# Transformer block with linear recurrence, retention and a product-key expert layer

A Trainium2 kernel in Tile, and a series of changes to it. Each change is traced through the code, then its result is given.

The kernel mixes 512 tokens through a recurrent path and a retention path, then applies an expert layer with 128 groups of 128 experts. The fp32 operands of `mm3` are cut into a high and a low F32R part, mostly by `split`, and `mm3` sums three products in PSUM. `s_stage` computes activations for each group; groups below `SPILL` go to DRAM in `gd`, and the others stay in a ring of SBUF tiles kept in `Gs`. The closing loop walks `order`: for each row `j` the vector engine multiplies the activations by a weight table cut from `wd`, and the tensor engine accumulates the product with `v` into `outs`. The last 128 tokens are served by a generator, `gen`, started before this loop and stepped inside it; tile slots and the tracked reads and writes order the engines.

## The inputs

The reference program's inputs, by name, type and shape:

~~~text
x: float32 [1, 512, 1024]
c: float32 [1, 1024]
ctx: float32 [1, 256, 1024]
c_ctx: float32 [1024]
mod_w: float32 [1, 1024, 6144]
mod_b: float32 [1, 6144]
norm1_g: float32 [1, 1024]
norm2_g: float32 [1, 1024]
w_in: float32 [1, 1024, 7168]
ret_decay: float32 [1, 2, 4]
conv_w: float32 [1, 4, 1024]
conv_b: float32 [1, 1024]
lru_wa: float32 [1, 2, 8, 128, 128]
lru_ba: float32 [1, 2, 1024]
lru_wx: float32 [1, 2, 8, 128, 128]
lru_bx: float32 [1, 2, 1024]
lru_lambda: float32 [1, 2, 1024]
w_ret_out: float32 [1, 1024, 1024]
w_lru_out: float32 [1, 1024, 1024]
w_out: float32 [1, 1024, 1024]
peer_wq: float32 [1, 1024, 1024]
peer_keys: float32 [1, 8, 2, 128, 64]
peer_u: float32 [1, 16384, 1024]
peer_v: float32 [1, 16384, 1024]
final_g: float32 [1024]
~~~

## The kernel

This version passes the check below. Parts that the changes do not touch are left out, as marked.

~~~python
import math
from contextlib import ExitStack
import numpy as np
import concourse.bass as bass
import concourse.tile as tile
from concourse import mybir
from concourse._compat import with_exitstack
from concourse.masks import make_identity
F32 = mybir.dt.float32
F32R = mybir.dt.float32r
F16 = mybir.dt.float16
I32 = mybir.dt.int32
U32 = mybir.dt.uint32
AF = mybir.ActivationFunctionType
OP = mybir.AluOpType
AX = mybir.AxisListType
PSUM = bass.MemoryType.PSUM
D = 1024
KT = 8
NX = 512
NC_ = 256
NT = NX + NC_
EPS = 1e-6
H = 8
TOPK = 16
ROWLEN = [16, 8, 5, 4, 3, 2, 2, 2] + [1] * 8
STARTS = [sum(ROWLEN[:a]) for a in range(16)]
NCAND = sum(ROWLEN)
COLS = {}
# ... lines 30 to 34 left out
NCOLS = _n
DT = 384
SPILL, RING = 57, 9
GFIRST, GSTEPS, SSTEPS = 10, 252, 124
AHEAD = 2
NROW = 4
TORD = (0, 1, 3, 2)
HG = 4
WG = 16
NG_ = DT // WG
WI = 8
@with_exitstack
def block_kernel(ctx: ExitStack, tc: tile.TileContext, A):
    nc = tc.nc
    V, S, PE, G, SY = nc.vector, nc.scalar, nc.tensor, nc.gpsimd, nc.sync
    def f(ap):
        return ap.bitcast(F32)
    def split(hi, lo, src):
        S.activation(hi, src, AF.Copy)
        V.tensor_tensor(lo, src, f(hi), op=OP.subtract)
    def mm3(out, wh, wl, xh, xl, start, stop):
        PE.matmul(out, wh, xh, start=start, stop=False)
        PE.matmul(out, wh, xl, start=False, stop=False)
        PE.matmul(out, wl, xh, start=False, stop=stop)
    const = ctx.enter_context(tc.tile_pool(name="const", bufs=1, reuse_waits="tile"))
    hp = ctx.enter_context(tc.tile_pool(name="hp", bufs=1, reuse_waits="tile"))
    dram = ctx.enter_context(tc.tile_pool(name="dram", bufs=1, space=bass.MemoryType.DRAM))
    front = ExitStack()
    wst = ctx.enter_context(tc.tile_pool(name="wst", bufs=2, reuse_waits="tile"))
    wsp = ctx.enter_context(tc.tile_pool(name="wsp", bufs=4, reuse_waits="tile"))
    psa = ExitStack()
    psA = psa.enter_context(tc.tile_pool(name="psA", bufs=3, space=PSUM, reuse_waits="tile"))
    def psum(cols=512, name="ps"):
        if cols > 512:
            return psA.tile([128, 1024], F32, name=name, tag="ps2")
        return psA.tile([128, 512], F32, name=name, tag="ps1", bufs=2)
    def load_split(src, st, sp):
        n, m = src.shape[1:]
        w = st.tile([128, n, m], F32, name="w", tag="w")
        SY.dma_start(w, src)
        wh = sp.tile([128, n, m], F32R, name="wh", tag="wh")
        wl = sp.tile([128, n, m], F32R, name="wl", tag="wl")
        split(wh, wl, w)
        return wh, wl
# ... lines 79 to 90 left out
    def prefetch(n):
        while plan and len(ahead) < n:
            ahead.append(load_split(plan.pop(0), wst, wsp))
    def wtile():
        prefetch(1)
        w = ahead.pop(0)
        prefetch(AHEAD)
        return w
    cols = const.tile([128, NCOLS], F32, name="cols")
    SY.dma_start(cols, A["cols"])
    def col(name, i=0, n=1):
        o, w = COLS[name]
        return cols[:, o + i:o + i + n]
    ident = const.tile([128, 128], F32, name="ident")
    make_identity(nc, ident)
    onesf = const.tile([128, 128], F32, name="onesf")
    V.memset(onesf, 1.0)
    mean256 = const.tile([128, 128], F32, name="mean256")
    S.activation(mean256, onesf, AF.Copy, scale=1.0 / 256)
    scol = const.tile([128, KT, 2], F32, name="scol")
# ... lines 111 to 114 left out
    mod1 = const.tile([128, KT, 2, 2], F32, name="mod1")
    modb1 = const.tile([128, KT, 2], F32, name="modb1")
    V.tensor_copy(modb1, col("mod_b", 0, 16).rearrange("p (q k) -> p k q", q=2))
    mod2 = const.tile([128, 32], F32, name="mod2")
    scal1 = const.tile([128, KT, 2], F32, name="scal1")
    hh = hp.tile([128, KT, NX], F32R, name="hh", tag="hh")
    hl = hp.tile([128, KT, NX], F32R, name="hl", tag="hl")
    mid = front.enter_context(tc.tile_pool(name="mid", bufs=1, reuse_waits="tile"))
    hcp = ExitStack()
    hc_ = hcp.enter_context(tc.tile_pool(name="hc", bufs=1, reuse_waits="tile"))
    ch = hc_.tile([128, KT, NC_], F32R, name="ch")
    cl = hc_.tile([128, KT, NC_], F32R, name="cl")
    sstk = ExitStack()
    st = sstk.enter_context(tc.tile_pool(name="start", bufs=1, reuse_waits="tile"))
    c2 = st.tile([2, D], F32, name="c2")
    SY.dma_start(c2, A["c2"])
    t2 = st.tile([2, D], F32, name="t2", tag="mscr")
# ... lines 132 to 134 left out
    sel = st.tile([2, 2, 128], F32, name="sel")
    V.tensor_copy(sel, ident[:2, :2].unsqueeze(2).to_broadcast([2, 2, 128]))
    m1 = mid.tile([128, 2, 2 * D], F32, name="m1")
# ... lines 138 to 143 left out
    xT = mid.tile([128, KT, NX], F32, name="xT", tag="m0")
    for k in range(0, KT, 4):
        SY.dma_start(xT[:, k:k + 4], A["xT"][:, k:k + 4])
    rstd = st.tile([128, NT], F32, name="rstd")
    def inv_rms(src, o, n):
        ps = psum(n if n == NX else D, name="ps_ss")
        ssq = st.tile([128, NX], F32, name="ssq")
        S.activation(ssq[:, :n], src[:, 0], AF.Square)
        for k in range(1, KT):
            sq = st.tile([128, NX], F32, name="sq", bufs=2)
# ... lines 154 to 160 left out
    def mod_load(k):
        if k < NROW:
            mw = st.tile([128, KT, 256], F32, name="mw", bufs=2)
            SY.dma_start(mw, A["mod_a"][k])
        else:
            mw = st.tile([128, 2, D], F32, name="mwc", bufs=4)
            SY.dma_start(mw, A["mod_c"][k - NROW])
        return mw
    def mod_rows1(k, mw, pr):
        for q in range(KT):
            PE.matmul(pr[:2, :256], scol[:, q], mw[:, q], start=q == 0, stop=q == KT - 1)
        row = st.tile([2, 256], F32, name="row", bufs=2)
        S.activation(row, pr[:2, :256], AF.Copy)
        for p in range(2):
            t = PE.transpose(pr[:, 256 + 2 * p:258 + 2 * p], row[:, 128 * p:128 * p + 128], ident[:2, :2])
        m = mod1[:, k]
        V.tensor_tensor(m, pr[:, 256:260].rearrange("p (q s) -> p q s", q=2), modb1[:, k].unsqueeze(2).to_broadcast([128, 2, 2]), op=OP.add)
        V.scalar_tensor_tensor(scal1[:, k], m[:, 1], 1.0, col("n1g", k).to_broadcast([128, 2]), op0=OP.add, op1=OP.mult)
        return t
    def mod_dots(k, mw, s):
        m = mod1[:, k]
        for p in range(2):
            scr = st.tile([128, D], F32, name="mscr")
            V.scalar_tensor_tensor(scr, mw[:, p], 1.0, crow[:, s], op0=OP.mult, op1=OP.mult, accum_out=m[:, p, s:s + 1])
        V.tensor_tensor(m[:, :, s], m[:, :, s], modb1[:, k], op=OP.add)
        V.scalar_tensor_tensor(scal1[:, k, s:s + 1], m[:, 1, s:s + 1], 1.0, col("n1g", k), op0=OP.add, op1=OP.mult)
    def normed(src, n, s, k, h_, l_):
        xn = st.tile([128, NX], F32, name="xn", bufs=2)
        shift = mod1[:, k, 0, s:s + 1]
        V.scalar_tensor_tensor(xn[:, :n], src[:, k], scal1[:, k, s:s + 1], rstd[:, s * NX:s * NX + n], op0=OP.mult, op1=OP.mult)
        S.activation(h_[:, k], xn[:, :n], AF.Identity, bias=shift)
        V.scalar_tensor_tensor(l_[:, k], xn[:, :n], shift, f(h_[:, k]), op0=OP.add, op1=OP.subtract)
    inv_rms(xT, 0, NX)
    KORD = (0, 4, 1, 2, 5, 6, 3, 7)
# ... lines 195 to 211 left out
    spin = const.tile([128, 24], F32, name="spin")
    V.tensor_copy(spin[:, 0:16], col("lam", 0, 16))
    SY.dma_start(spin[:, 16:24], A["rd"].to_broadcast([128, 8]))
    sp = const.tile([128, 24], F32, name="sp")
    sp_w = const.tile([128, 24], F32, name="sp_w")
    sp_z = const.tile([128, 24], F32, name="sp_z")
    sp_q = const.tile([128, 24], F32, name="sp_q")
# ... lines 219 to 231 left out
    sp4 = const.tile([128, 16], F32, name="sp4")
    V.tensor_scalar(sp4, sp[:, 0:16], 4.0, None, op0=OP.mult)
    nsp4 = const.tile([128, 16], F32, name="nsp4")
    V.tensor_scalar(nsp4, sp[:, 0:16], -4.0, None, op0=OP.mult)
    hb = const.tile([128, 32], F32, name="hb")
    V.tensor_scalar(hb, col("ba", 0, 32), 0.5, None, op0=OP.mult)
    epsc = const.tile([128, 1], F32, name="epsc")
    V.memset(epsc, EPS)
    lgam = const.tile([128, 8], F32, name="lgam")
    V.tensor_scalar(lgam, sp[:, 16:24], -1.0, None, op0=OP.mult)
    nlgam = sp[:, 16:24]
    lg768 = const.tile([128, 4], F32, name="lg768")
# ... lines 244 to 251 left out
    eg = front.enter_context(tc.tile_pool(name="eg", bufs=1, reuse_waits="tile", side="right"))
    lru = mid.tile([128, KT, NX], F32, name="lru", tag="m0")
    ret = mid.tile([128, KT, NX], F32, name="ret", tag="m1")
    def proj_ctx(out, wh, wl):
        for k in range(KT):
            mm3(out[:, NX:NT], wh[:, k], wl[:, k], ch[:, k], cl[:, k], k == 0, k == KT - 1)
    def proj(out, wh, wl, xh=None, xl=None, ctx_too=False):
        xh, xl = (hh, hl) if xh is None else (xh, xl)
        for k in range(KT):
            mm3(out[:, :NX], wh[:, k], wl[:, k], xh[:, k], xl[:, k], k == 0, k == KT - 1)
        if ctx_too:
            proj_ctx(out, wh, wl)
    def lru_in(c, pu, pp):
        u = lp.tile([128, NT], F32, name="u")
# ... lines 266 to 273 left out
        uh = lp.tile([128, NT], F32R, name="uh")
        ul = lp.tile([128, NT], F32R, name="ul")
        split(uh, ul, u)
        x5 = lp.tile([128, NX], F32, name="x5", tag="q")
        S.activation(x5, pp, AF.Copy)
        g5 = lp.tile([128, NX], F32, name="g5")
# ... lines 280 to 285 left out
    def lru_scan(c, u, uh, ul, g5):
        gwh, gwl = wtile()
        roots = lp.tile([128, 2, NT], F32, name="roots")
        decays, ins = [], []
        for d in range(2):
            gates = []
            for q in range(2):
# ... lines 293 to 295 left out
                gt = roots[:, d] if q == 0 else lp.tile([128, NT], F32, name="gi", bufs=2)
# ... lines 297 to 300 left out
            a = lp.tile([128, NT], F32, name="a", bufs=2)
            q = lp.tile([128, NT], F32, name="q")
# ... lines 303 to 321 left out
    def rope_split(hi, lo, p, scale=1.0):
        x = rp.tile([128, NX], F32, name="rx", tag="P", bufs=2)
        t = rp.tile([128, NX], F32, name="rt", bufs=1)
        S.activation(x, p[:, :NX], AF.Copy, scale=scale)
        for a in (0, 64):
            b = 64 - a
            V.tensor_tensor(t[a:a + 64], x[b:b + 64], ssin[b:b + 64], op=OP.mult)
        V.tensor_tensor(x, x, cos, op=OP.mult)
        V.tensor_tensor(x, x, t, op=OP.add)
        split(hi, lo, x)
    def head(h):
        sx = rp.tile([128, 896], F32, name="sx")
        sc = rp.tile([128, 640], F32, name="sc")
        def distance(n, base):
            t = rp.tile([128, n], F32, name="dist", tag="rt", bufs=1)
            G.iota(t, pattern=[[1, n]], base=base, channel_multiplier=-1, allow_small_or_imprecise_dtypes=True)
            return t
# ... lines 339 to 341 left out
        t1 = rp.tile([128, 128], F32, name="dt1", tag="P", bufs=2)
        t2 = rp.tile([128, 128], F32, name="dt2", tag="P", bufs=2)
# ... lines 344 to 349 left out
        for i in (0, 320):
            t1 = rp.tile([128, 320], F32, name="dt1", tag="P", bufs=2)
# ... lines 352 to 356 left out
        kh = rp.tile([128, NT], F32R, name="kh")
        kl = rp.tile([128, NT], F32R, name="kl")
        rope_split(kh[:, :NX], kl[:, :NX], pk)
        split(kh[:, NX:], kl[:, NX:], pk[:, NX:NT])
        qh = rp.tile([128, NX], F32R, name="qh")
        ql = rp.tile([128, NX], F32R, name="ql")
        rope_split(qh, ql, pq, 128.0 ** -0.5)
        yield
        vh = rp.tile([128, 6, 256], F32R, name="vh")
        vl = rp.tile([128, 6, 256], F32R, name="vl")
        wv = [wtile() for i in range(2)]
        for t2 in range(3):
# ... lines 369 to 375 left out
            vm = rp.tile([128, 2], F32, name="vm", bufs=2)
# ... lines 377 to 384 left out
        for j in range(6):
            pS = psum(name="pS")
            mm3(pS, kh[:, 128 * j:128 * j + 128], kl[:, 128 * j:128 * j + 128], qh, ql, True, True)
            P = rp.tile([128, NX], F32, name="P", bufs=2)
# ... lines 389 to 393 left out
            Ph = rp.tile([128, NX], F32R, name="Ph", bufs=2)
            Pl = rp.tile([128, NX], F32R, name="Pl", bufs=2)
# ... lines 396 to 401 left out
        for m in range(2):
            sq = rp.tile([128, NX], F32, name="osq", tag="P", bufs=2)
# ... lines 404 to 407 left out
        def gated(m):
            pp = psum(name="p3")
            proj(pp, *wtile())
            g3 = rp.tile([128, NX], F32, name="g3", tag="P", bufs=2)
            S.activation(g3, pp, AF.Tanh, scale=0.5)
            V.scalar_tensor_tensor(g3, g3, 1.0, pp, op0=OP.add, op1=OP.mult)
            return g3
# ... lines 415 to 417 left out
        mean = rp.tile([128, NX], F32, name="mean", tag="rt", bufs=1)
# ... lines 419 to 421 left out
        for m, tag in enumerate(("qh", "ql")):
            d.append(rp.tile([128, NX], F32, name=f"d{m}", tag=tag))
# ... lines 424 to 429 left out
    def gate_tanh(c, g, pool=None):
        pg = psum(D if pool is None else NX, name="pgm")
        proj(pg, *wtile())
        gates[c, g] = (pool or eg).tile([128, NX], F32, name=f"t{g}", tag=f"t{g + 1}" if pool else f"t{c}{g}")
        S.activation(gates[c, g], pg[:, :NX], AF.Tanh, scale=0.5)
    with ExitStack() as es:
        lps = ExitStack()
        lp = lps.enter_context(tc.tile_pool(name="lp", bufs=1, reuse_waits="tile", side="right"))
        rp = es.enter_context(tc.tile_pool(name="rp", bufs=1, reuse_waits="tile"))
        cos = rp.tile([128, NX], F32, name="cos")
        ssin = rp.tile([128, NX], F32, name="ssin")
        SY.dma_start(cos, A["cos"])
        SY.dma_start(ssin, A["ssin"])
        for h in range(4):
            hd = head(h)
            next(hd)
            if h == 0:
# ... lines 447 to 449 left out
                proj_ctx(pk, *first[2])
            else:
                pu, pp, pk, pq = psum(NT, name="pu"), psum(name="p5"), psum(NT, name="pk"), psum(name="pq")
                proj(pu, *wtile(), ctx_too=True)
                proj(pp, *wtile())
                li = lru_in(2 * h, pu, pp)
                proj(pk, *wtile(), ctx_too=True)
                proj(pq, *wtile())
            hd.send((pk, pq))
            lru_scan(2 * h, *li)
            next(hd)
            pu, pp = psum(NT, name="pu"), psum(name="p5")
            proj(pu, *wtile(), ctx_too=True)
            proj(pp, *wtile())
            li = lru_in(2 * h + 1, pu, pp)
            next(hd)
            lru_scan(2 * h + 1, *li)
            if h == 3:
                lps.close()
                lm = front.enter_context(tc.tile_pool(name="lm", bufs=1, reuse_waits="tile", side="right"))
                lruh = lm.tile([128, KT, NX], F32R, name="lruh")
                lrul = lm.tile([128, KT, NX], F32R, name="lrul")
                for c in range(KT):
                    split(lruh[:, c], lrul[:, c], lru[:, c])
            next(hd)
            if h == 3:
                for c, g in early:
                    gate_tanh(c, g)
            next(hd, None)
    hcp.close()
    g1c, sh2, sc2, g2c = (mod2[:, 8 * i:8 * i + 8] for i in range(4))
    scal2 = const.tile([128, KT], F32, name="scal2")
    x1d = dram.tile([128, 4, D], F32, name="x1d")
    with ExitStack() as es:
        mg = es.enter_context(tc.tile_pool(name="mg", bufs=2, reuse_waits="tile"))
        modb = mg.tile([128, 4, D], F32, name="modb", tag="x1", bufs=1)
        scrow = modb[:, 0]
        SY.dma_start(scrow, A["c_row"].to_broadcast([128, D]))
        def silu_row():
            t = modb[:, 1]
            S.activation(t, scrow, AF.Tanh, scale=0.5)
            V.tensor_scalar(t, t, 1.0, 0.5, op0=OP.add, op1=OP.mult)
            V.tensor_tensor(scrow, scrow, t, op=OP.mult)
        def mod_rows(j0):
            for j in range(j0, j0 + 4):
                mw = modb[:, 1 + j % 3]
                SY.dma_start(mw, A["mod_t"][j])
                V.scalar_tensor_tensor(mw, mw, 1.0, scrow, op0=OP.mult, op1=OP.mult, accum_out=mod2[:, j:j + 1])
        silu_row()
        reth = mg.tile([128, KT, NX], F32R, name="reth", bufs=1)
        retl = mg.tile([128, KT, NX], F32R, name="retl", bufs=1)
        for c in range(KT):
            split(reth[:, c], retl[:, c], ret[:, c])
        yh = mid.tile([128, KT, NX], F32R, name="yh", tag="m0")
        yl = mid.tile([128, KT, NX], F32R, name="yl", tag="m1")
        for c in range(KT):
            for g, (sh_, sl_) in ((1, (lruh, lrul)), (0, (reth, retl))):
                if (c, g) not in early:
                    gate_tanh(c, g, mg)
                t = gates[c, g]
                pm = psum(name="pmm")
# ... lines 511 to 513 left out
            V.tensor_tensor(t1, t1, t2, op=OP.add)
            V.tensor_scalar(t1, t1, 0.5, None, op0=OP.mult)
            split(yh[:, c], yl[:, c], t1)
            if c < 4:
                mod_rows(8 * c)
# ... lines 519 to 521 left out
        psa.close()
        psS = ctx.enter_context(tc.tile_pool(name="psS", bufs=2, space=PSUM, reuse_waits="tile"))
        psw = ExitStack()
        psW = psw.enter_context(tc.tile_pool(name="psW", bufs=1, space=PSUM, reuse_waits="tile"))
        def ps_of(name, pool):
            if pool is psS:
                return psS.tile([128, 512], F32, name=name, tag="pS")
            return psW.tile([128, 512], F32, name=name, tag="pps", bufs=2)
        wo = []
        for q, (pool, th, tl) in enumerate(((lm, "lruh", "lrul"), (mg, "reth", "retl"))):
            wo.append([pool.tile([128, 4, KT, 128], F32R, name=f"wo{t}", tag=t, bufs=1) for t in (th, tl)])
            for c in range(4):
                w = wst.tile([128, KT, 128], F32, name="w", tag="w")
                SY.dma_start(w, A["w_out"][4 * q + c])
                split(wo[q][0][:, c], wo[q][1][:, c], w)
        x1 = mg.tile([128, KT, NX], F32, name="x1", tag="x1", bufs=1)
        h2h = hp.tile([128, KT, NX], F32R, name="h2h", tag="hh")
        h2l = hp.tile([128, KT, NX], F32R, name="h2l", tag="hl")
        HN = NX // 2
        for hf in range(2):
            if hf:
                wqs = [load_split(A["wq"][i], wst, wsp) for i in range(HG)]
            tk = slice(HN * hf, HN * hf + HN)
            ps = ps_of("ps_ss2", psW)
            for c in range(KT):
                pm = ps_of("pout", psS)
                wh, wl = (t[:, c % 4] for t in wo[c // 4])
                for k in range(KT):
                    mm3(pm[:, :HN], wh[:, k], wl[:, k], yh[:, k, tk], yl[:, k, tk], k == 0, k == KT - 1)
                xc = mg.tile([128, HN], F32, name="xc")
                SY.dma_start(xc, A["xT"][:, c, tk])
                V.scalar_tensor_tensor(x1[:, c, tk], pm[:, :HN], g1c[:, c:c + 1], xc, op0=OP.mult, op1=OP.add)
                sq = mg.tile([128, HN], F32, name="sq2", tag="t1") if c else mg.tile([128, HN], F32, name="ssq", bufs=1)
                S.activation(sq, x1[:, c, tk], AF.Square)
                if c == 0:
                    ssq = sq
                else:
                    V.tensor_tensor(ssq, ssq, sq, op=OP.add)
            PE.matmul(ps[:, :HN], onesf, ssq, start=True, stop=True)
            rstd = mg.tile([128, HN], F32, name="rstd2", bufs=1)
            V.tensor_scalar(rstd, ps[:, :HN], 1.0 / D, EPS, op0=OP.mult, op1=OP.add)
            S.activation(rstd, rstd, AF.Sqrt)
            V.reciprocal(rstd, rstd)
            for c in range(KT):
                t1 = mg.tile([128, HN], F32, name="t1")
                V.scalar_tensor_tensor(t1, x1[:, c, tk], scal2[:, c:c + 1], rstd, op0=OP.mult, op1=OP.mult)
                S.activation(h2h[:, c, tk], t1, AF.Identity, bias=sh2[:, c:c + 1])
                V.scalar_tensor_tensor(h2l[:, c, tk], t1, sh2[:, c:c + 1], f(h2h[:, c, tk]), op0=OP.add, op1=OP.subtract)
            for c in range(KT):
                pt = ps_of("ptok", psW)
                for q in range(2):
                    PE.transpose(pt[:, 128 * q:128 * q + 128], x1[:, c, HN * hf + 128 * q:HN * hf + 128 * q + 128], ident)
                xt = mg.tile([128, 2, 128], F32, name="xt", tag="xt")
                S.activation(xt, pt[:, :HN].rearrange("p (t n) -> p t n", t=2), AF.Copy)
                SY.dma_start(x1d[:, 2 * hf:2 * hf + 2, 128 * c:128 * c + 128], xt)
    front.close()
    LOW = -3.0e38
    ndt = DT // 128
    pb = ctx.enter_context(tc.tile_pool(name="pb", bufs=1, reuse_waits="tile"))
    wd = dram.tile([128, NG_, 128, WG], F32, name="wd")
    def top16(vals, idx, src, scr):
        V.max(vals[:, 0:8], src)
        V.max_index(idx[:, 0:8], vals[:, 0:8], src)
        V.match_replace(scr, vals[:, 0:8], src, LOW)
        V.max(vals[:, 8:16], scr)
        V.max_index(idx[:, 8:16], vals[:, 8:16], scr)
    def top_keys(pool, lists, s, h):
        vals, idx = lists
        for p in range(2):
            scr = pool.tile([128, 128], F32, name="tscr", bufs=2)
            top16(vals[:, h, p], idx[:, h, p], s[:, p], scr)
    def top_pairs(pool, lists, **big):
        vals, idx = lists
        cand = pool.tile([128, H, NCAND], F32, name="cand")
        for a in range(8):
            V.tensor_tensor(cand[:, :, STARTS[a]:STARTS[a] + ROWLEN[a]], vals[:, :, 1, :ROWLEN[a]],
                            vals[:, :, 0, a:a + 1].to_broadcast([128, H, ROWLEN[a]]), op=OP.add)
        V.tensor_tensor(cand[:, :, 42:50], vals[:, :, 0, 8:16], vals[:, :, 1, 0:1].to_broadcast([128, H, 8]), op=OP.add)
        top = pool.tile([128, H, 16], F32, name="top")
        ci = pool.tile([128, H, 16], U32, name="ci")
        for h in range(H):
            scr = pool.tile([128, NCAND], F32, name="cscr", bufs=2)
            top16(top[:, h], ci[:, h], cand[:, h], scr)
        g = pool.tile([128, H, 16], F32, name="g", bufs=2)
        V.tensor_tensor(g, top, top[:, :, 0:1].to_broadcast([128, H, 16]), op=OP.subtract)
        S.activation(g, g, AF.Exp)
        gs = pool.tile([128, H], F32, name="gs")
        V.tensor_reduce(gs, g, axis=AX.X, op=OP.add)
        V.reciprocal(gs, gs)
        gk = pool.tile([128, 16, H], F32, name="gk", bufs=2)
        V.tensor_tensor(gk.rearrange("p k h -> p h k"), g, gs.unsqueeze(2).to_broadcast([128, H, 16]), op=OP.mult)
        lst = pool.tile([128, 2, 16, H], F16, name="lst")
        V.tensor_copy(lst.rearrange("p q m h -> p h q m"), idx)
        dif = pool.tile([128, 2, 16, H], F16, name="dif")
        V.tensor_copy(dif[:, :, 0], lst[:, :, 0])
        V.tensor_tensor(dif[:, :, 1:], lst[:, :, 1:], lst[:, :, :15], op=OP.subtract)
        cf = pool.tile([128, 16, H], F16, name="cf")
        V.tensor_copy(cf.rearrange("p k h -> p h k"), ci)
        e1 = pool.tile([128, 16, H], F32, name="e1", bufs=2)
        e2 = pool.tile([128, 16, H], F32, name="e2", bufs=2)
        def total(out, prod, w):
            n = w // 2
            while n > 1:
                V.tensor_tensor(prod[:, :n], prod[:, :n], prod[:, n:2 * n], op=OP.add)
                n //= 2
            V.tensor_tensor(out, prod[:, 0], prod[:, 1], op=OP.add)
        for k0, w in ((0, 8), (8, 16)):
            def at(x, n):
                return x[:, :n].unsqueeze(2).to_broadcast([128, n, 8, H])
            def work(name, n, bufs=1):
                return pool.tile([128, 16, 8, H], F16, name=name, **(big or dict(bufs=bufs)))[:, :n]
            ck = cf[:, k0:k0 + 8]
            mask, prod = work("mask", w), work("prod", w, 2)
            V.tensor_tensor(mask, ck.unsqueeze(1).to_broadcast([128, w, 8, H]), at(starts, w), op=OP.is_ge)
            V.tensor_tensor(prod, mask, at(dif[:, 0], w), op=OP.mult)
            total(e1[:, k0:k0 + 8], prod, w)
            prod = work("prod", 8, 2)
            V.tensor_tensor(prod, mask[:, :8], at(nlens, 8), op=OP.mult)
            b = pool.tile([128, 8, H], F16, name="b", bufs=2)
# ... lines 641 to 644 left out
            mask, prod = work("mask", w), work("prod", w, 2)
            V.tensor_tensor(mask, b.unsqueeze(1).to_broadcast([128, w, 8, H]), at(ranks, w), op=OP.is_ge)
            V.tensor_tensor(prod, mask, at(dif[:, 1], w), op=OP.mult)
            total(e2[:, k0:k0 + 8], prod, w)
        return gk, e1, e2
    ranks = pb.tile([128, 16, H], F16, name="ranks")
    starts = pb.tile([128, 16, H], F16, name="starts")
    nlens = pb.tile([128, 16, H], F16, name="nlens")
    for m in range(16):
        G.memset(ranks[:, m], float(m))
        G.memset(starts[:, m], float(STARTS[m]))
        G.memset(nlens[:, m], -float(ROWLEN[m - 1]) if m else 0.0)
    def key_lists(pool, t):
        return pool.tile([128, H, 2, 16], F32, name=f"vals{t}"), pool.tile([128, H, 2, 16], U32, name=f"idx{t}")
    sd = dram.tile([128, H, 2, 128], F32, name="sd")
    acc = pb.tile([128, D], F32, name="acc")
    fgr = pb.tile([128, D], F32, name="fgr")
    SY.dma_start(fgr, A["fg"].to_broadcast([128, D]))
    g2r = pb.tile([128, D], F32, name="g2r")
    for n in range(2):
        pg = psS.tile([128, 512], F32, name="pg2", tag="pS")
        for c in range(4):
            dg = pb.tile([128, 128], F32, name="dg")
            V.tensor_scalar(dg, ident, g2c[:, 4 * n + c:4 * n + c + 1], None, op0=OP.mult)
            PE.matmul(pg[:, 128 * c:128 * c + 128], onesf, dg, start=True, stop=True)
        S.activation(g2r[:, 512 * n:512 * n + 512], pg, AF.Copy)
    gd = dram.tile([128, SPILL, DT], F32, name="gd")
    Gs = {}
    def s_stage(j):
        ps = psS.tile([128, 512], F32, name="pS")
        uh, ul = load_split(A["uT"][j], wst, wsp)
        for k in range(KT):
            mm3(ps[:, :DT], uh[:, k], ul[:, k], h2h[:, k, :DT], h2l[:, k, :DT], k == 0, k == KT - 1)
        gt = pb.tile([128, DT], F32, name="gt", bufs=RING)
        S.activation(gt, ps[:, :DT], AF.Gelu_apprx_tanh)
        if j < SPILL:
            SY.dma_start(gd[:, j], gt)
        else:
            Gs[j] = gt
    s_next = 0
    def s_more(n=1):
        nonlocal s_next
        for _ in range(n):
            if s_next < 128:
                s_stage(s_next)
                s_next += 1
    gpx = ExitStack()
    gp = gpx.enter_context(tc.tile_pool(name="gp", bufs=1, reuse_waits="tile"))
    act = gp.tile([128, 128], F32, name="act")
    gg = gp.tile([128, 128], F32, name="gg")
    ei = gp.tile([128, 128], I32, name="ei")
    h2t = gp.tile([128, D], F32, name="h2t")
    def gather_prep(pool):
        lists = key_lists(pool, ndt)
        for h in range(H):
            s = pool.tile([128, 2, 128], F32, name="sc", bufs=4)
            SY.dma_start(s, sd[:, h])
            top_keys(pool, lists, s, h)
        g, e1, e2 = top_pairs(pool, lists)
        ef = pool.tile([128, H, 16], F32, name="ef")
        V.scalar_tensor_tensor(ef, e1, 128.0, e2, op0=OP.mult, op1=OP.add)
        V.tensor_copy(ei, ef.rearrange("p a b -> p (a b)"))
        S.activation(gg, g.rearrange("p a b -> p (a b)"), AF.Copy)
        for n in range(2):
            pt = psW.tile([128, 512], F32, name="pt", tag="pq", bufs=4)
# ... lines 710 to 714 left out
    def gather_rows():
        for j in range(128):
            row = gp.tile([128, D], F32, name="row", bufs=4)
# ... lines 718 to 723 left out
        for j in range(128):
            row = gp.tile([128, D], F32, name="row", bufs=4)
# ... lines 726 to 732 left out
    with ExitStack() as es:
        p1 = es.enter_context(tc.tile_pool(name="p1", bufs=1, reuse_waits="tile"))
        lists = [key_lists(p1, t) for t in range(ndt)]
        kw = p1.tile([128, H, 256], F32, name="kw", tag="stg", bufs=2)
        SY.dma_start(kw, A["keys"].rearrange("h p k -> p h k"))
        HN = NX // 2
        for h0 in range(0, H, HG):
            ws = [load_split(A["wq"][h0 + i], wst, wsp) for i in range(HG)] if h0 else wqs
            s_more(1)
            pqs = [psW.tile([128, 512], F32, name="ppq", tag="pq", bufs=4) for _ in range(HG)]
            for hf in range(2):
# ... lines 744 to 747 left out
                for i, pq in enumerate(pqs):
                    h = h0 + i
                    q = p1.tile([128, HN], F32, name="pqf", tag="ohB", bufs=2)
                    S.activation(q, pq[:, HN * hf:HN * hf + HN], AF.Copy)
                    pS = psW.tile([128, 512], F32, name="pps", bufs=2)
                    for tt in range(2):
                        t = 2 * hf + tt
                        PE.matmul(pS[:, 256 * tt:256 * tt + 256], q[:, 128 * tt:128 * tt + 128], kw[:, h], start=True, stop=True)
                        s = p1.tile([128, 2, 128], F32, name="sc", bufs=4)
# ... lines 757 to 761 left out
        iof = p1.tile([128, 128], F32, name="iof")
        G.iota(iof, pattern=[[1, 128]], base=0, channel_multiplier=0, allow_small_or_imprecise_dtypes=True)
        iota = p1.tile([128, 128, 2], F16, name="iota")
        V.tensor_copy(iota, iof.unsqueeze(2).to_broadcast([128, 128, 2]))
        iota8 = iota.unsqueeze(1).to_broadcast([128, 8, 128, 2])
        SC = 2.0 ** 14
        slots = gslot = done = 0
        gen = None
        for t in TORD:
# ... lines 771 to 776 left out
            for src in (e1, e2, g):
                pt = psW.tile([128, 512], F32, name="pt", tag="pq", bufs=4)
                PE.transpose(pt[:, :128], src.rearrange("p a b -> p (a b)"), ident)
                tr.append(pt)
            e1T = p1.tile([128, 128], F16, name="e1T")
            e2T = p1.tile([128, 128], F16, name="e2T")
            ghT = p1.tile([128, 128], F16, name="ghT")
            glT = p1.tile([128, 128], F16, name="glT")
# ... lines 785 to 788 left out
            for tg in range(128 // WG):
                stg = p1.tile([128, 128, WG], F32, name="stg", bufs=2)
                for t0 in range(0, WG, 16):
                    o = tg * WG + t0
                    B = p1.tile([128, 8, 128, 2], F16, name="ohB", bufs=2)
                    Ah = p1.tile([128, 8, 128, 2], F16, name="ohAh", bufs=2)
                    Al = p1.tile([128, 8, 128, 2], F16, name="ohAl", bufs=2)
                    def tok(x):
                        return x[:, o:o + 16].rearrange("p (g i) -> p g i", i=2).unsqueeze(2).to_broadcast([128, 8, 128, 2])
# ... lines 798 to 801 left out
                    for q in range(4):
                        pw = psW.tile([128, 4, 128], F32, name="pw", tag="pq", bufs=4)
                        for i in range(4):
                            x = 4 * q + i
                            xg, xi = divmod(x, 2)
                            PE.matmul(pw[:, i], B[:, xg, :, xi], Ah[:, xg, :, xi], start=True, stop=False)
                            PE.matmul(pw[:, i], B[:, xg, :, xi], Al[:, xg, :, xi], start=False, stop=True)
                        S.activation(stg[:, :, t0 + 4 * q:t0 + 4 * q + 4], pw.rearrange("p t i -> p i t"), AF.Copy, scale=1.0 / SC)
                    slots += 1
                    s_more((SPILL + RING - 1) * slots // NG_ - s_next)
                SY.dma_start(wd[:, t * (128 // WG) + tg], stg)
                if gen:
                    gslot += 1
                    with tc.issue_after(paced.ins):
                        while done < GFIRST * gslot // (8 * (ndt - TORD.index(ndt))):
                            done += 1
                            next(gen)
    psw.close()
    psO = ctx.enter_context(tc.tile_pool(name="psO", bufs=1, space=PSUM, reuse_waits="tile"))
    ph = gpx.enter_context(tc.tile_pool(name="ph", bufs=1, reuse_waits="tile"))
    outs = [psO.tile([128, D], F32, name=f"po{t}") for t in range(ndt)]
    def finish(t, src, xt):
        xo = gp.tile([128, D], F32, name="xo", tag="row", bufs=4)
        ss = gp.tile([128, 2], F32, name="ss", bufs=4)
        hs = [slice(512 * n, 512 * n + 512) for n in range(2)]
        for n, o in enumerate(hs):
            V.tensor_tensor(xo[:, o], src[:, o], g2r[:, o], op=OP.mult)
            V.tensor_tensor(xo[:, o], xo[:, o], xt[:, o], op=OP.add)
            S.activation(xt[:, o], xo[:, o], AF.Square, accum_out=ss[:, n:n + 1])
        V.tensor_tensor(ss[:, 0:1], ss[:, 0:1], ss[:, 1:2], op=OP.add)
        S.activation(ss[:, 0:1], ss[:, 0:1], AF.Sqrt, scale=1.0 / D, bias=epsc)
        V.reciprocal(ss[:, 0:1], ss[:, 0:1])
        for o in hs:
            V.scalar_tensor_tensor(xo[:, o], xo[:, o], ss[:, 0:1], fgr[:, o], op0=OP.mult, op1=OP.mult)
            SY.dma_start(A["out"][0, 128 * t:128 * t + 128, o], xo[:, o])
    def load_x1(t):
        if t in (1, 2):
            xt = ph.tile([128, D], F32, name="xt", tag="vw", bufs=2)
        else:
            xt = gp.tile([128, D], F32, name="xt", tag="row", bufs=4)
        SY.dma_start(xt, x1d[:, t])
        return xt
    wts = {}
    NR = 128 - SPILL
    order, q = [], 0
    for i in range(NR):
        order.append(SPILL + i)
        while q < SPILL * (i + 1) // NR:
            order.append(q)
            q += 1
    s_first = s_next
    last = []
    for n_, j in enumerate(order):
        ring = j >= SPILL
        while s_next < min(128, s_first + (128 - s_first) * (n_ + 1) // SSTEPS) or (ring and s_next <= j):
            s_more()
        if ring:
            a = Gs.pop(j)
        else:
            a = ph.tile([128, DT], F32, name="gr", bufs=2)
            SY.dma_start(a, gd[:, j])
        if j // WI not in wts:
            wt = ph.tile([128, NG_, WI, WG], F32, name="wt" if ring else "wu", bufs=2 if ring else 1)
            SY.dma_start(wt, wd[:, :, j // WI * WI:j // WI * WI + WI, :])
            wts[j // WI] = wt
        wt = wts[j // WI]
        v = ph.tile([128, D], F32, name="vw", bufs=2)
        SY.dma_start(v, A["v"][128 * j:128 * j + 128])
        vh, vl = (ph.tile([128, D], F32R, name=f"vw{m}", bufs=2) for m in "hl")
        ah, al = (ph.tile([128, DT], F32R, name=f"a{m}", bufs=2) for m in "hl")
        split(vh, vl, v)
        af = ph.tile([128, DT], F32, name="af")
        paced = V.tensor_tensor(af.rearrange("p (g t) -> p g t", t=WG), a.rearrange("p (g t) -> p g t", t=WG), wt[:, :, j % WI], op=OP.mult)
        split(ah, al, af)
        last.append((ah, al, vh, vl))
        if n_ == 125:
            with tc.issue_after(paced.ins):
                S.activation(gp.tile([128, 1], F32, name="ws"), epsc, AF.Sqrt)
        if n_ != 126:
            for t in range(ndt):
                for n in range(2):
                    for i, (ah, al, vh, vl) in enumerate(last):
                        mm3(outs[t][:, 512 * n:512 * n + 512], ah[:, 128 * t:128 * t + 128], al[:, 128 * t:128 * t + 128],
                            vh[:, 512 * n:512 * n + 512], vl[:, 512 * n:512 * n + 512], n_ == 0, n_ == 127 and i == 1)
                if n_ == 127:
                    finish(t, outs[t], load_x1(t))
            last = []
        with tc.issue_after(paced.ins):
            while gen and done < GFIRST + GSTEPS * (n_ + 1) // 128:
                done += 1
                if next(gen, 1):
                    gen = None
                    finish(ndt, acc, load_x1(ndt))
    gpx.close()
def layouts(x, c, ctx, c_ctx, mod_w, mod_b, norm1_g, norm2_g, w_in, ret_decay, conv_w, conv_b,
            lru_wa, lru_ba, lru_wx, lru_bx, lru_lambda, w_ret_out, w_lru_out, w_out,
            peer_wq, peer_keys, peer_u, peer_v, final_g):
    def cm(v):
        return np.asarray(v).reshape(-1, 128).T
    def chan(t):
        return np.asarray(t).T.reshape(KT, 128, -1).transpose(1, 0, 2)
    def wt(w, n=128):
        w = np.asarray(w)
        return w.reshape(KT, 128, -1, n).transpose(2, 1, 0, 3)
    w_in = np.asarray(w_in)[0]
    mod_w = np.asarray(mod_w)[0]
# ... lines 908 to 917 left out
    w_qk = w_in[:, :1024].reshape(D, 8, 2, 2, 32).transpose(0, 1, 3, 2, 4).reshape(D, 1024)
    return dict(
        xT=chan(x[0]), cT=chan(ctx[0]),
        cols=np.concatenate([cm(c[0]), cm(c_ctx), cm(norm1_g[0]), cm(norm2_g[0]), cm(mod_b[0]), cm(conv_w[0]),
# ... lines 922 to 926 left out
        mod_t=mod_w[:, 2048:].T.reshape(32, 128, 1024),
        w_in=wt(np.concatenate([w_qk, w_in[:, 2048:]], 1)),
        w_v=wt(w_in[:, 1024:2048], 256),
        gate_w=gates.transpose(2, 3, 0, 1, 4).reshape(8, 128, 4, 128),
# ... lines 931 to 935 left out
def kernel(**inputs):
# ... lines 937 to 940 left out
    for name, a in layouts(**inputs).items():
        arrays[f"in_{name}_dram"] = a = np.ascontiguousarray(a)
        aps[name] = nc.dram_tensor(f"in_{name}_dram", a.shape, mybir.dt.from_np(a.dtype), kind="ExternalInput").ap()
    aps["out"] = nc.dram_tensor("out_0_dram", (1, NX, D), F32, kind="ExternalOutput").ap()
# ... lines 945 to 949 left out
~~~

## The check

Each version is built for the chip and then run in the instruction-level simulator with its race detector on. The run must end, and the outputs must be finite and agree with the reference within bounds. A version can fail by a data race (a PSUM bank conflict among them), a semaphore race, a deadlock, NaN or inf, wrong values, a read of memory that it has not written, or a refusal by the build. The simulator fills memory that was never written with NaN and refuses most reads of bytes that still belong to an earlier tile. Tile gives a tile its slot at its first write; tiles of one tag take their slots in the order in which the code first writes them, while other ready work may be reordered; a deadlock over slots is found when the kernel is built.

## Change 1, to the kernel above

~~~diff
--- before.py
+++ after.py
@@ -843,12 +843,20 @@
         return xt
     wts = {}
     NR = 128 - SPILL
+    spilled = [*range(SPILL // WI * WI, SPILL), *range(SPILL // WI * WI)]
     order, q = [], 0
     for i in range(NR):
         order.append(SPILL + i)
-        while q < SPILL * (i + 1) // NR:
-            order.append(q)
+        while q < SPILL * (i - 1) // (NR - 2):
+            order.append(spilled[q])
             q += 1
+    def table(j):
+        gr = j // WI
+        if gr not in wts:
+            wt = ph.tile([128, NG_, WI, WG], F32, name="wt" if WI * gr + WI > SPILL else "wu", bufs=2)
+            SY.dma_start(wt, wd[:, :, WI * gr:WI * gr + WI, :])
+            wts[gr] = wt
+        return wts[gr]
     s_first = s_next
     last = []
     for n_, j in enumerate(order):
~~~

The change makes `order` take the spilled rows of the last, partial table group first, spaces them by a new formula, and defines a helper `table` that the loop does not yet call. Two things are to be checked: whether `order` still holds each of the 128 rows exactly once, and whether the tables tagged `wt` and `wu` are requested in an order that their slots can serve.

`NR` is 71 and `spilled` is 56 followed by 0 to 55, which makes 57 entries. The `for` appends rows 57 to 127, one per trip. The bound `SPILL * (i - 1) // (NR - 2)` is -1 at `i = 0`, 0 at `i = 1` and 57 * 69 // 69 = 57 at `i = 70`. It never falls, and each pass raises `q` by one, so `q` takes 0 to 56 once each. `order` holds 71 + 57 = 128 distinct rows.

The loop still loads tables itself under `if j // WI not in wts:`. Row 57 comes first and loads group 7 as `wt`. Row 56 follows row 60 and finds group 7 in `wts`. Ring rows request groups 7 to 15 in ascending order from two slots: group 9 is requested at row 72, and group 7's last reader, row 63, stands earlier. Rows 0 to 55 request groups 0 to 6 from one `wu` slot, and a group's eight rows all precede the next group's first. Each load takes a slot whose readers stand before it.

Verdict: it passes the check.

Result: the version passed the check.

## Change 2, to the kernel above

~~~diff
--- before.py
+++ after.py
@@ -35,7 +35,8 @@
 NCOLS = _n
 DT = 384
 SPILL, RING = 57, 9
-GFIRST, GSTEPS, SSTEPS = 10, 252, 124
+GFIRST, GSTEPS, SSTEPS = 10, 252, 116
+HELD = 4
 AHEAD = 2
 NROW = 4
 TORD = (0, 1, 3, 2)
@@ -874,10 +875,10 @@
         paced = V.tensor_tensor(af.rearrange("p (g t) -> p g t", t=WG), a.rearrange("p (g t) -> p g t", t=WG), wt[:, :, j % WI], op=OP.mult)
         split(ah, al, af)
         last.append((ah, al, vh, vl))
-        if n_ == 125:
+        if n_ == 127 - HELD:
             with tc.issue_after(paced.ins):
                 S.activation(gp.tile([128, 1], F32, name="ws"), epsc, AF.Sqrt)
-        if n_ != 126:
+        if n_ < 128 - HELD or n_ == 127:
             for t in range(ndt):
                 for n in range(2):
                     for i, (ah, al, vh, vl) in enumerate(last):
~~~

The change sets `SSTEPS` to 116, issues the `Sqrt` preload earlier, and defers the matmuls of the last `HELD` = 4 steps to `n_ == 127`. Two things are to be checked: whether all four deferred sets of `ah`, `al`, `vwh` and `vwl` can get slots under `bufs=2`, and whether the `stop` flag at `i == 1` suits an accumulation over four sets.

`HELD` is 4, so `if n_ < 128 - HELD or n_ == 127:` skips the matmuls at `n_` = 124, 125 and 126. Every step asks for a new `ah`, `al`, `vwh` and `vwl`, each tag with `bufs=2`. Step 124 takes one `vwh` slot and step 125 the other, and, apart from the subtract inside `split`, all readers of both tiles are in the pass at 127.

At step 126 `split(vh, vl, v)` has to write a third `vwh`. The closing pass goes bank by bank, with four sets in each: in bank `t` = 0, `n` = 0 the two held sets are followed by matmuls that read step 126's `vwh`. The Trainium skill, "TensorE: Matmul & The Clock Gate", has matmuls start in program order, so, issued in the order the code writes them, the five later banks' reads of the held sets stand behind those. Step 126 waits for a slot, the slot for the later banks, and these for step 126. `ah` closes the same circle.

`i == 1` also raises `stop` at the second of four sets, but the slots stop the build before any matmul runs.

Verdict: it deadlocks.

Result: the version deadlocked.

~~~text
DeadlockException: Deadlock detected!
Tile vwh_18011 (needed by I-18015, InstActivation from kernel.py::54) is waiting for a slot of tag 'vwh' (without tag= or offset=, a tile's tag is its name) of pool 'ph' (bufs=2); all of that tag's slots are held by vwh_17958, vwh_17982.
Tile xt_18100 (needed by I-18101, InstDMACopy from kernel.py::843) is waiting for a slot of tag 'vw' of pool 'ph' (bufs=2); all of that tag's slots are held by vw_18009, vw_18023.
Tile af_18031 (needed by I-18032, InstTensorTensor from kernel.py::875) is waiting for a slot of tag 'af' (without tag= or offset=, a tile's tag is its name) of pool 'ph' (bufs=1); all of that tag's slots are held by af_18017.
[cut]
~~~

## Change 3, on top of change 1

~~~diff
--- before.py
+++ after.py
@@ -34,7 +34,7 @@
     _n += _w
 NCOLS = _n
 DT = 384
-SPILL, RING = 57, 9
+SPILL, RING = 56, 9
 GFIRST, GSTEPS, SSTEPS = 10, 252, 124
 AHEAD = 2
 NROW = 4
@@ -868,16 +868,13 @@
         else:
             a = ph.tile([128, DT], F32, name="gr", bufs=2)
             SY.dma_start(a, gd[:, j])
-        if j // WI not in wts:
-            wt = ph.tile([128, NG_, WI, WG], F32, name="wt" if ring else "wu", bufs=2 if ring else 1)
-            SY.dma_start(wt, wd[:, :, j // WI * WI:j // WI * WI + WI, :])
-            wts[j // WI] = wt
-        wt = wts[j // WI]
+        wt = table(j)
         v = ph.tile([128, D], F32, name="vw", bufs=2)
         SY.dma_start(v, A["v"][128 * j:128 * j + 128])
         vh, vl = (ph.tile([128, D], F32R, name=f"vw{m}", bufs=2) for m in "hl")
         ah, al = (ph.tile([128, DT], F32R, name=f"a{m}", bufs=2) for m in "hl")
         split(vh, vl, v)
+        table(order[min(n_ + 3, 127)])
         af = ph.tile([128, DT], F32, name="af")
         paced = V.tensor_tensor(af.rearrange("p (g t) -> p g t", t=WG), a.rearrange("p (g t) -> p g t", t=WG), wt[:, :, j % WI], op=OP.mult)
         split(ah, al, af)
~~~

The change lowers `SPILL` to 56, fetches weight tables through `table` with two slots per tag, and requests the table for three steps ahead after `split(vh, vl, v)`. Two things are to be checked: whether the slot each early `wt` or `wu` load takes is freed by reads that can already proceed, and whether `gd`, `Gs` and `order` agree under the new `SPILL`.

`table` gives `wt` to groups 7 to 15 and `wu` to groups 0 to 6, each tag with two slots, so a load needs the slot of the group two before it. That group's last row lies nine rows of the same kind before the new group's first row. The request comes three steps early, so the last read stands at least six steps before it. Row 72 opens group 9 at index 27 of `order` and is requested at `n_` = 24; row 63, the last of group 7, is read at `n_` = 11. Row 16 opens group 2, requested at `n_` = 37; row 7 is read at `n_` = 19. Those reads use tables loaded earlier still.

`spilled` is now 0 to 55 and `NR` is 72. The bound ends at 56 * 70 // 70 = 56, so `order` holds 72 + 56 rows. `s_stage` and the loop split at the same `SPILL`: 56 rows fit `gd`, and rows 56 to 127 are each popped from `Gs` once. At the first row, 56, `s_next` is already past 56, so every `gd` row is written before any is read.

Verdict: it passes the check.

Result: the version passed the check.

## Change 4, on top of change 3

~~~diff
--- before.py
+++ after.py
@@ -870,11 +870,12 @@
             SY.dma_start(a, gd[:, j])
         wt = table(j)
         v = ph.tile([128, D], F32, name="vw", bufs=2)
-        SY.dma_start(v, A["v"][128 * j:128 * j + 128])
+        vd = SY.dma_start(v, A["v"][128 * j:128 * j + 128])
+        with tc.issue_after(vd.ins):
+            table(order[min(n_ + 3, 127)])
         vh, vl = (ph.tile([128, D], F32R, name=f"vw{m}", bufs=2) for m in "hl")
         ah, al = (ph.tile([128, DT], F32R, name=f"a{m}", bufs=2) for m in "hl")
         split(vh, vl, v)
-        table(order[min(n_ + 3, 127)])
         af = ph.tile([128, DT], F32, name="af")
         paced = V.tensor_tensor(af.rearrange("p (g t) -> p g t", t=WG), a.rearrange("p (g t) -> p g t", t=WG), wt[:, :, j % WI], op=OP.mult)
         split(ah, al, af)
~~~

The change moves the look-ahead `table` call up behind the load of `v` and uses `tc.issue_after(vd.ins)` to queue its DMA after that load. Two things are to be checked: whether the `wt` or `wu` slot that DMA needs is released by reads not waiting on anything queued behind it, and whether every read of `wt` still follows its table's load.

`tc.issue_after(vd.ins)` puts the table's `SY.dma_start` behind the load of `v` on the same engine. Tags `wt` and `wu` have two slots each, so a load needs the slot of the group two before it. That group's last row stands nine rows of the same kind before the new group's first, and the request is three steps early. The read that frees the slot is therefore at least six steps older: group 9 is requested at `n_` = 24, and row 63 of group 7 is read at `n_` = 11. That multiply needs its own `a`, its own table and the `af` slot, all supplied by work traced before this load. The load of `v` waits for a `vw` slot, which `split` two steps earlier frees; that needs its own `v` and matmuls of earlier steps. Nothing waited for is queued behind.

`table` enters a tile in `wts` in the same call that issues its DMA, and `wt = table(j)` returns that tile. The multiply on `wt[:, :, j % WI]` is traced later and waits for its data. The added edge removes no dependency.

Verdict: it passes the check.

Result: the version passed the check.
